# A change to a kernel

A Trainium2 kernel in Tile. Each change is traced through the code before it is run; then its result is given, and at the end why.

## The inputs

From the reference program:

~~~python
D_MODEL = 1024
BATCH = 1
SEQ = 512
DEPTH = 1
HEAD_DIM = 64
FOX_HEADS = 8
MOBA_HEADS = 8
FOX_WIDTH = FOX_HEADS * HEAD_DIM
MOBA_WIDTH = MOBA_HEADS * HEAD_DIM
ROPE_DIM = HEAD_DIM // 4
ROPE_THETA = 500000.0
FOX_Q_BLOCK = 128
FOX_FORGET_BIAS = 2.0
MOBA_BLOCK = 256
MOBA_TOPK = 3
MOBA_Q_CHUNK = 32
RMS_EPS = 1e-6
IN_SPLITS = (FOX_WIDTH, FOX_WIDTH, FOX_WIDTH, FOX_WIDTH,
             MOBA_WIDTH, MOBA_WIDTH, MOBA_WIDTH, MOBA_WIDTH,
             D_MODEL, D_MODEL, FOX_HEADS)
IN_WIDTH = 4 * FOX_WIDTH + 4 * MOBA_WIDTH + 2 * D_MODEL + FOX_HEADS
kernel_name = "fox_moba_gated_hybrid"
_drawn_inputs = setup_inputs
def setup_inputs(seed: int = 0) -> dict:
    key = jax.random.key(seed)
    ks = jax.random.split(key, 12)
    f32 = jnp.float32
    x = jax.random.normal(ks[0], (BATCH, SEQ, D_MODEL), f32)
    norm_g = 1.0 + 0.02 * jax.random.normal(ks[1], (DEPTH, D_MODEL), f32)
    w_in = jax.random.normal(ks[2], (DEPTH, D_MODEL, IN_WIDTH), f32) * D_MODEL ** -0.5
    b_f = FOX_FORGET_BIAS + 0.1 * jax.random.normal(ks[3], (DEPTH, FOX_HEADS), f32)
    b_gate = 0.02 * jax.random.normal(ks[4], (DEPTH, 2, D_MODEL), f32)
    fox_q_g = 1.0 + 0.02 * jax.random.normal(ks[5], (DEPTH, HEAD_DIM), f32)
    fox_k_g = 1.0 + 0.02 * jax.random.normal(ks[6], (DEPTH, HEAD_DIM), f32)
    moba_q_g = 1.0 + 0.02 * jax.random.normal(ks[7], (DEPTH, HEAD_DIM), f32)
    moba_k_g = 1.0 + 0.02 * jax.random.normal(ks[8], (DEPTH, HEAD_DIM), f32)
    w_fox = jax.random.normal(ks[9], (DEPTH, FOX_WIDTH, D_MODEL), f32) * FOX_WIDTH ** -0.5
    w_moba = jax.random.normal(ks[10], (DEPTH, MOBA_WIDTH, D_MODEL), f32) * MOBA_WIDTH ** -0.5
    w_out = jax.random.normal(ks[11], (DEPTH, D_MODEL, D_MODEL), f32) * D_MODEL ** -0.5
    return {"x": x, "norm_g": norm_g, "w_in": w_in, "b_f": b_f, "b_gate": b_gate,
            "fox_q_g": fox_q_g, "fox_k_g": fox_k_g, "moba_q_g": moba_q_g,
            "moba_k_g": moba_k_g, "w_fox": w_fox, "w_moba": w_moba, "w_out": w_out}
def setup_inputs(seed=0):
    import zlib
    import numpy as np
    out = dict(_drawn_inputs(seed))
    spreads = {}
    factors = {'norm_g': 8.0,
     'b_f': 6.431,
     'b_gate': 8.0,
     'fox_q_g': 8.0,
     'fox_k_g': 8.0,
     'moba_q_g': 8.0,
     'moba_k_g': 8.0}
    for name, (base, spread) in spreads.items():
        noise = np.random.default_rng([zlib.crc32(name.encode()), seed]).standard_normal(out[name].shape)
        drawn = base * np.exp(spread * noise) if base else spread * noise
        out[name] = __import__('jax').numpy.asarray(drawn.astype(out[name].dtype))
    for name, factor in factors.items():
        out[name] = (out[name] * factor).astype(out[name].dtype)
    return out
~~~

## The kernel

This version passes the check below. Parts that the changes do not touch are left out, as marked.

~~~python
from contextlib import ExitStack
import concourse.bass as bass
import concourse.tile as tile
from concourse import mybir
from concourse._compat import with_exitstack
F32 = mybir.dt.float32
F32R = mybir.dt.float32r
F16 = mybir.dt.float16
AF = mybir.ActivationFunctionType
OP = mybir.AluOpType
AX = mybir.AxisListType
P = 128
S = 512
D = 1024
NT = S // P
KT = D // P
HD = 64
CW = 256
EPS = 1e-6
PSC = 16384.0
NEG = -3.0e38
WARM = 9
WR = 4
C_NG, C_BG, C_FQ, C_FK, C_MQ, C_MK, C_BF, C_GQ, C_GK, C_END = 0, 8, 24, 25, 26, 27, 28, 36, 52, 68
@with_exitstack
def fox_moba_kernel(ctx: ExitStack, tc, xT, x, w_in, w_fl, w_fox, w_moba, w_out, cst, rope, out):
    nc = tc.nc
    V, A, G, T = nc.vector, nc.scalar, nc.gpsimd, nc.tensor
    con = ctx.enter_context(tc.tile_pool(name="con", bufs=1))
    sb = ctx.enter_context(tc.tile_pool(name="sb", bufs=1))
    dr = ctx.enter_context(tc.tile_pool(name="dr", bufs=1, space=bass.MemoryType.DRAM))
    ps = ctx.enter_context(tc.tile_pool(name="ps", bufs=1, space=bass.MemoryType.PSUM))
    stage = {}
    def enter(name):
        if stage:
            stage.pop("guard").__exit__(None, None, None)
        stage["guard"] = tc.tile_pool(name=name, bufs=1, reuse_waits="tile")
        stage["pool"] = stage["guard"].__enter__()
    def t2(tag, bufs, name, shape=(P, 512), dt=F32):
        pool = stage["pool"] if tag in ("qs", "ys") else sb
        return pool.tile(list(shape), dt, name=name, tag=tag, bufs=bufs)
    def pst(tag, bufs, name):
        return ps.tile([P, 512], F32, name=name, tag=tag, bufs=bufs)
    def pj(name):
        return pst("pj", 2, name)
    def tp(name):
        return pst("tp", 3, name)
    XT, RAW = {}, {}
    def first_loads():
        def xt(eng, k):
            XT[k] = t2("y", 15, f"xt{k}")
            eng.dma_start(out=XT[k], in_=xT[:, k, :])
        def w(k0, k1):
            j = k0 // 2
            if j not in RAW:
                RAW[j] = sb.tile([P, 4, CW], F32, name=f"wr_qk{j}", tag="wr", bufs=WR)
            for c, nm in enumerate(("fqa", "fka")):
                nc.sync.dma_start(out=RAW[j].rearrange("p (k c) w -> p k c w", c=2)[:, k0 - 2 * j:k1 - 2 * j, c, :],
                                  in_=w_in[COLS[nm] // CW, :, k0:k1, :])
        nc.scalar.dma_start(out=cs, in_=cst)
        AFTER = {0: ((0, 1),), 1: ((1, 2), (2, 3)), 2: ((3, 4),), 3: ((4, 6),), 5: ((6, 8),)}
# ... lines 62 to 66 left out
    COLS = {}
# ... lines 68 to 76 left out
    cs = con.tile([P, C_END], F32, name="cs")
    rp = con.tile([P, NT, 32], F32, name="rp")
    wfl = con.tile([P, KT, 8], F32, name="wfl")
    def col(c, n=1):
        return cs[:, c:c + n]
    ident = con.tile([P, P], F32, name="ident")
    mask = con.tile([P, 512], F32, name="mask")
    enter("start")
    first_loads()
    triU = stage["pool"].tile([P, P], F32, name="triU")
    ones = stage["pool"].tile([P, P], F32, name="ones")
# ... lines 88 to 91 left out
    A.activation(wsc, wsc, AF.Square)
    wps = pst("tp", 3, "warm_ps")
    for i in range(WARM):
        T.matmul(wps.rearrange("p (n c) -> p n c", c=P), warm, warm[:, None, :].to_broadcast([P, 4, P]), start=True, stop=True)
    G.memset(ones, 1.0)
    G.affine_select(ident, ones, pattern=[[1, P]], compare_op=OP.is_equal, fill=0.0,
# ... lines 98 to 103 left out
    def last_on(engine):
        return next(i for i in reversed(nc.cur_bb.bb.instructions) if i.engine == engine)
    def behind(engine=mybir.EngineType.DVE):
        return tc.issue_after(last_on(engine))
    Gh = con.tile([P, KT, S], F32R, name="Gh")
    Gl = con.tile([P, KT, S], F32R, name="Gl")
    Z = {}
    def split_x(*ks):
        for k in ks:
            Z[k] = [stage["pool"].tile([P, S], F32R, name=f"Z{hl}{k}") for hl in "hl"]
            for c in (slice(0, 256), slice(256, S)) if k == 0 else (slice(0, S),):
                xt = XT[k][:, c]
                zh, zl = (z[:, c] for z in Z[k])
                A.activation(zh, xt, AF.Copy, scale=col(C_NG + k))
                with behind():
                    V.scalar_tensor_tensor(zl, xt, col(C_NG + k), zh.bitcast(F32), op0=OP.mult, op1=OP.subtract)
    chunks = {}
    def split(src, n, name, half=False):
        hi = sb.tile([P, 4, 264], F32R, name=f"wh_{name}", tag="wh", bufs=4)
        lo = sb.tile([P, 4, 264], F32R, name=f"wl_{name}", tag="wl", bufs=4)
        A.activation(hi[:, :, 0:n], src, AF.Copy)
        for eng, q in ((V, slice(0, 2)), (G, slice(2, 4))) if half else ((V, slice(0, 4)),):
            eng.tensor_tensor(out=lo[:, q, 0:n], in0=src[:, q], in1=hi[:, q, 0:n].bitcast(F32), op=OP.subtract)
        return hi, lo
    def load_fl(name, c0, hf):
        raw = sb.tile([P, 4, CW], F32, name=f"wr_{name}{hf}", tag="qk", bufs=4)
        nc.sync.dma_start(out=raw, in_=w_in[c0 // CW, :, 4 * hf:4 * hf + 4, :])
        hi, lo = split(raw, CW, f"{name}{hf}")
        f = wfl[:, 4 * hf:4 * hf + 4, :]
        A.activation(hi[:, :, CW:264], f, AF.Copy)
        V.tensor_tensor(out=lo[:, :, CW:264], in0=f, in1=hi[:, :, CW:264].bitcast(F32), op=OP.subtract)
        chunks.setdefault(name, []).append((hi, lo))
    def first_split(j, pieces):
        wide = "p (k c) -> p k c"
        raw = RAW[j].rearrange("p a b -> p (a b)").rearrange(wide, c=512)
        hi, lo = (sb.tile([P, 4, 264], F32R, name=f"w{q}_qk{j}", tag=f"w{q}", bufs=4)
                  .rearrange("p a b -> p (a b)")[:, 0:1024].rearrange(wide, c=512) for q in "hl")
        for ks, c, on_v, xs in pieces:
# ... lines 142 to 148 left out
            split_x(*xs)
        chunks.setdefault("qk", []).append((hi, lo))
    def joint():
        banks = [pst(tag, 2 if tag == "pj" else 3, f"qk_{i}") for i, tag in enumerate(("pj", "pj", "lg", "lg"))]
        for kk in range(KT):
            hi, lo = (w[:, kk % 2] for w in chunks["qk"][kk // 2])
            zh, zl = Z[kk]
            for c in (slice(0, CW), slice(CW, 512)) if kk < 2 else (slice(0, 512),):
                for t in range(NT):
                    st = slice(t * P, (t + 1) * P)
                    for i, (z, w) in enumerate(((zh, hi), (zh, lo), (zl, hi))):
                        T.matmul(banks[t][:, c], z[:, st], w[:, c], start=(kk == 0 and c.start == 0 and i == 0),
                                 stop=(kk == KT - 1 and i == 2), skip_group_check=True)
        return banks
    HALF = [False]
    loads, preps, first_prep = [], [], {}
    done = {"loads": 0, "preps": 0}
    def pump(i):
        while True:
            j = done["loads"]
            if j < len(loads) and (j < WR or loads[j - WR][1] < done["preps"] - loads[j][2]):
                loads[j][0]()
                done["loads"] += 1
            elif done["preps"] < len(preps) and done["preps"] <= i + 3:
                preps[done["preps"]]()
                done["preps"] += 1
            else:
                return
    def stream(name):
# ... lines 178 to 187 left out
        for hf in range(cnt):
            raw = {}
            def load(hf=hf, raw=raw):
                raw[0] = sb.tile([P, 4, CW], F32, name=f"wr_{name}{hf}", tag="wr", bufs=WR)
                (nc.gpsimd if soft else nc.sync).dma_start(out=raw[0], in_=w[n, :, 4 * hf:4 * hf + 4, :])
            def prep(hf=hf, raw=raw):
                chunks.setdefault(name, []).append(split(raw[0], CW, f"{name}{hf}", HALF[0] and name[1] in "qkvz"))
            loads.append((load, len(preps), int(soft)))
            preps.append(prep)
    ms2 = con.tile([P, NT, 2], F32, name="ms2")
    mm = con.tile([P, NT], F32, name="mm")
    r = con.tile([P, NT], F32, name="r")
    e2 = con.tile([P, NT], F32, name="e2")
    mh = con.tile([P, 8], F32, name="mh")
    def x_stats():
        G.memset(mh, -0.5)
        for t in range(NT):
            for hf in range(2):
                xt = t2("u", 4, f"x{t}{hf}") if t == NT - 1 else t2("y", 15, f"x{t}{hf}")
                nc.sync.dma_start(out=xt, in_=x[t * P:(t + 1) * P, hf * 512:(hf + 1) * 512])
                A.activation(xt, xt, AF.Square, accum_out=ms2[:, t, hf:hf + 1])
        V.tensor_add(mm, ms2[:, :, 0], ms2[:, :, 1])
        V.tensor_scalar(mm, mm, 1.0 / D, EPS, op0=OP.mult, op1=OP.add)
        V.tensor_scalar(e2, mm, EPS, None, op0=OP.mult)
        G.tensor_tensor(out=r, in0=mm, in1=mh[:, :NT], op=OP.pow)
    rbc = stage["pool"].tile([P, S], F32, name="rbc")
    def norm_row():
        p = pst("lg", 3, "p_rbc")
        for t in range(NT):
            T.transpose(p[:, t * P:(t + 1) * P], r[:, t:t + 1].to_broadcast([P, P]), ident)
        A.activation(rbc, p, AF.Copy)
    def normalise(*ks):
        for k in ks:
            V.scalar_tensor_tensor(XT[k], XT[k], col(C_NG + k), rbc, op0=OP.mult, op1=OP.mult)
            A.activation(Gh[:, k, :], XT[k], AF.Copy)
            V.tensor_tensor(out=Gl[:, k, :], in0=XT[k], in1=Gh[:, k, :].bitcast(F32), op=OP.subtract)
    HT = S // 2
    S_dram = [dr.tile([P, 4, 2, HT], F32, name=f"s_dram{i}") for i in range(2)]
    S_AT = {"S3": (0, 0), "S2": (0, 1), "S1": (1, 0), "S4": (1, 1)}
    SB = []
    def make_sums(k):
        a, b = XT[k], XT[k + 4]
        f0, f1 = (t2("y", 15, "sum_f") for _ in range(2))
        s3, s2, s1, s4 = f0[:, 0:HT], f0[:, HT:S], f1[:, 0:HT], f1[:, HT:S]
        for o, x, y, op in ((s3, a[:, 0:HT], a[:, HT:S], OP.subtract), (s1, a[:, HT:S], b[:, HT:S], OP.add),
                            (s2, s1, a[:, 0:HT], OP.subtract), (s4, b[:, 0:HT], s2, OP.subtract)):
            V.tensor_tensor(out=o, in0=x, in1=y, op=op)
        def store():
            for d, f in zip(S_dram, (f0, f1)):
                G.dma_start(out=d[:, k], in_=f.rearrange("p (s t) -> p s t", t=HT))
        return store
    def load_sums():
        for i in range(2):
            lo, hi = (stage["pool"].tile([P, 4, 2, HT], F32R, name=f"S{i}{hl}") for hl in "lh")
            SB.append([hi, lo])
            nc.gpsimd.dma_start(out=SB[i][1].bitcast(F32), in_=S_dram[i])
    def split_sum(what):
        i, j = S_AT[what]
        hi, lo = (x[:, :, j] for x in SB[i])
        A.activation(hi, lo.bitcast(F32), AF.Copy)
        V.tensor_tensor(out=lo, in0=lo.bitcast(F32), in1=hi.bitcast(F32), op=OP.subtract)
    def left(what, k):
        if what[0] == "S":
            i, j = S_AT[what]
            return [x[:, k, j] for x in SB[i]]
        t, kk = int(what[1]) - 1, 4 * (int(what[2]) - 1) + k
        return [x[:, kk, t * HT:(t + 1) * HT] for x in (Gh, Gl)]
    QN, VT = {}, {}
    xf = con.tile([P, NT, 8], F32, name="xf")
    def mm3(o, pairs, lo_first=False):
        n = len(pairs)
        for i, (a, b) in enumerate(pairs):
            T.matmul(o, a, b, start=(i == 0), stop=(i == n - 1))
    def unit_mm(p, name, t, hfs=(0, 1), first=True, last=True):
        n = CW
        for hf in hfs:
            hi, lo = chunks[name][hf]
            for k in range(4):
                kk = 4 * hf + k
                st = slice(t * P, (t + 1) * P)
                T.matmul(p[:, :n], Gh[:, kk, st], hi[:, k, :n], start=(kk == 0), stop=False)
                T.matmul(p[:, :n], Gh[:, kk, st], lo[:, k, :n], start=False, stop=False)
                T.matmul(p[:, :n], Gl[:, kk, st], hi[:, k, :n], start=False, stop=(kk == KT - 1))
    def evac_qk(p, name, t):
        if name not in QN:
            QN[name] = sb.tile([P, NT, CW], F32, name=f"qn_{name}", tag="qk", bufs=4)
        A.activation(QN[name][:, t, :], p[:, :CW], AF.Copy)
        if t % 2:
            norm_qk(name, slice(t - 1, t + 1))
            if name[0] == "m":
                do_rope(name, slice(t - 1, t + 1))
    def norm_qk(name, ts):
        qn = QN[name][:, ts, :]
        sq = t2("u", 4, "sq", (P, 2, CW))
        ss = sb.tile([P, 2, 4], F32, name="ss", tag="ss", bufs=4)
        ff = sb.tile([P, 2, 4], F32, name="ff", tag="ff", bufs=4)
        A.activation(sq, qn, AF.Square)
        V.tensor_reduce(out=ss, in_=sq.rearrange("p t (h d) -> p t h d", d=HD), axis=AX.X, op=OP.add)
        if name in ("fqa", "fka"):
            V.scalar_tensor_tensor(ss, ss, 1.0 / HD, e2[:, ts, None].to_broadcast([P, 2, 4]), op0=OP.mult, op1=OP.add)
        else:
            V.tensor_scalar(ss, ss, 1.0 / HD, EPS, op0=OP.mult, op1=OP.add)
        f2 = ff.rearrange("p t h -> p (t h)")
        G.tensor_tensor(out=f2, in0=ss.rearrange("p t h -> p (t h)"), in1=mh, op=OP.pow)
        q3 = qn.rearrange("p t (h d) -> p (t h) d", d=HD)
        G.tensor_tensor(out=q3, in0=q3, in1=f2[:, :, None].to_broadcast([P, 8, HD]), op=OP.mult)
    ones4 = con.tile([4, P], F32, name="ones4")
    V.memset(ones4, 1.0)
    VS, SV = {}, {}
    def evac_v(p, name, t):
        if not t:
            both = sb.tile([P, 2, NT * CW], F32, name=f"v_{name}", tag="v", bufs=2)
            VS[name] = both[:, 0, :].rearrange("p (t c) -> p t c", c=CW)
            VT[name] = both[:, 1, :].bitcast(F16).rearrange("p (t h d) -> p t h d", h=4, d=P)
        v = VS[name][:, t, :]
        if name == "fva":
            rt = r[:, t:t + 1]
            A.activation(v, p[:, :CW], AF.Copy, scale=rt)
            V.scalar_tensor_tensor(xf[:, t, :], p[:, CW:264], rt, col(C_BF, 8), op0=OP.mult, op1=OP.add)
            return
        A.activation(v, p[:, :CW], AF.Copy)
        if t == NT - 1:
            split_v(name)
    def split_v(name):
        mx, m4, dg = (sb.tile([n, c], F32, name=f"{nm}_{name}", tag=nm, bufs=2)
                      for nm, n, c in (("vmx", P, 4), ("vm4", 4, 2), ("vdg", 4, 4)))
        sv = SV[name] = sb.tile([P, 4], F32, name=f"sv_{name}", tag="sv", bufs=2)
        vs = VS[name].rearrange("p t (h d) -> p h t d", d=HD)
        V.tensor_reduce(out=mx, in_=vs, axis=AX.XY, op=OP.max, apply_absolute_value=True)
        p = tp("p_mx")
        T.transpose(p[:4, :P], mx, ident)
        V.tensor_reduce(out=m4[:, 0:1], in_=p[:4, :P], axis=AX.X, op=OP.max)
        V.tensor_scalar(m4[:, 1:2], m4[:, 0:1], 1.0e-30, 1.0 / PSC, op0=OP.max, op1=OP.mult)
        V.reciprocal(m4[:, 0:1], m4[:, 1:2])
        V.tensor_scalar(dg, ident[:4, :4], m4[:, 0:1], None, op0=OP.mult)
        T.matmul(p[:, P:P + 4], ones4, dg, start=True, stop=True)
        V.tensor_copy(sv, p[:, P:P + 4])
        for h in range(4):
            hi, lo = (VT[name][:, :, h, q * HD:(q + 1) * HD] for q in range(2))
            A.activation(hi, vs[:, h], AF.Copy, scale=sv[:, h:h + 1])
            V.scalar_tensor_tensor(lo, vs[:, h], sv[:, h:h + 1], hi, op0=OP.mult, op1=OP.subtract)
    CA = {}
    def rope_tables():
        nc.sync.dma_start(out=rp, in_=rope)
        for nm, c in (("mq", C_GQ), ("mk", C_GK)):
            tab = con.tile([P, NT, 32], F32, name=f"tab_{nm}")
            g = col(c, 16)
            G.tensor_tensor(out=tab[:, :, 0:16], in0=rp[:, :, 0:16],
                            in1=g[:, None, :].to_broadcast([P, NT, 16]), op=OP.mult)
            G.tensor_tensor(out=tab[:, :, 16:24], in0=rp[:, :, 16:24],
                            in1=g[:, None, 8:16].to_broadcast([P, NT, 8]), op=OP.mult)
            G.tensor_tensor(out=tab[:, :, 24:32], in0=rp[:, :, 24:32],
                            in1=g[:, None, 0:8].to_broadcast([P, NT, 8]), op=OP.mult)
            CA[nm] = tab
    def do_rope(name, ts):
        qn = QN[name][:, ts, :].rearrange("p t (h d) -> p t h d", d=HD)
        tab = CA[name[:2]]
        ra = stage["pool"].tile([P, 2, 4, 16], F32, name="ra", tag="ra", bufs=2)
        rb = stage["pool"].tile([P, 2, 4, 16], F32, name="rb", tag="rb", bufs=1)
        G.tensor_tensor(out=ra, in0=qn[:, :, :, 0:16],
                        in1=tab[:, ts, None, 0:16].to_broadcast([P, 2, 4, 16]), op=OP.mult)
        G.tensor_tensor(out=rb[:, :, :, 0:8], in0=qn[:, :, :, 8:16],
                        in1=tab[:, ts, None, 16:24].to_broadcast([P, 2, 4, 8]), op=OP.mult)
        G.tensor_tensor(out=rb[:, :, :, 8:16], in0=qn[:, :, :, 0:8],
                        in1=tab[:, ts, None, 24:32].to_broadcast([P, 2, 4, 8]), op=OP.mult)
        G.tensor_tensor(out=qn[:, :, :, 0:16], in0=ra, in1=rb, op=OP.add)
    def first_v(name, tags, at, then):
# ... lines 355 to 368 left out
    def unit(name, t):
        def go():
            p = pj(f"pj_{name}{t}")
            unit_mm(p, name, t)
            if name[1] == "v":
                evac_v(p, name, t)
            else:
                evac_qk(p, name, t)
        return go
    def tr_mm(p, name, c):
        cc = slice(c * P, (c + 1) * P)
        for hf in range(2):
            hi, lo = chunks[name][hf]
            for k in range(4):
                kk = 4 * hf + k
                gh, gl = Z[kk] if name[0] == "f" else (Gh[:, kk, :], Gl[:, kk, :])
                T.matmul(p, hi[:, k, cc], gh, start=(kk == 0), stop=False)
                T.matmul(p, hi[:, k, cc], gl, start=False, stop=False)
                T.matmul(p, lo[:, k, cc], gh, start=False, stop=(kk == KT - 1))
    ZS = {}
    def unit_z(name, c):
        def go():
            p = (tp if name == "fzb" else pj)(f"pz_{name}{c}")
            tr_mm(p, name, c)
            z = t2("y", 15, f"zs_{name}{c}")
            s = t2("y", 15, "sg") if name == "mzb" else t2("u", 4, "sg")
            if name[0] == "f":
                V.tensor_tensor(out=z, in0=p, in1=rbc, op=OP.mult)
                A.activation(s, z, AF.Tanh, scale=0.5)
                V.scalar_tensor_tensor(z, s, 1.0, z, op0=OP.add, op1=OP.mult)
            else:
                A.activation(s, p, AF.Tanh, scale=0.5)
                V.scalar_tensor_tensor(z, s, 1.0, p, op0=OP.add, op1=OP.mult)
            ZS[name[0], 2 * (name[2] == "b") + c] = z
        return go
    LR = con.tile([64, S], F32R, name="LR")
    KLt, Q2t = {}, {}
    def zero_kl():
        for o in range(2):
            Q2t[o] = stage["pool"].tile([P, S], F32R, name=f"Q2{o}")
        for b in range(2):
            for o in range(2):
                KLt.setdefault(o, []).append(stage["pool"].tile([P, S], F32R, name=f"KL{o}{b}"))
        for o in range(2):
            rows = slice(HD, P) if o == 0 else slice(0, HD)
            for tl in KLt[o] + [Q2t[o]]:
                G.memset(tl[rows, :].bitcast(F32), 0.0)
    FG = []
    def forget_exp():
        f2 = xf.rearrange("p t h -> p (t h)")
        FG.extend(stage["pool"].tile([P, NT * 8], F32, name=f"fg_{i}") for i in range(7))
        na, e = FG[:2]
        V.tensor_scalar(na, f2, -1.0, None, op0=OP.mult)
        V.tensor_tensor(out=na, in0=na, in1=f2, op=OP.min)
        A.activation(e, na, AF.Exp)
    def forget():
# ... lines 425 to 427 left out
        pre = stage["pool"].tile([P, NT, 8], F32, name="fg_pre")
        V.tensor_scalar(d, e, 2.0, None, op0=OP.add)
        V.reciprocal(d, d)
        V.tensor_tensor(out=s, in0=e, in1=d, op=OP.mult)
        V.tensor_tensor(out=s2, in0=s, in1=s, op=OP.mult)
        V.tensor_scalar(acc, s2, 1.0 / 17, None, op0=OP.mult)
        for k in (15, 13, 11, 9, 7, 5, 3):
            V.scalar_tensor_tensor(acc, acc, 1.0 / k, s2, op0=OP.add, op1=OP.mult)
        V.scalar_tensor_tensor(acc, acc, 1.0, s, op0=OP.add, op1=OP.mult)
        V.tensor_scalar(lf, f2, 0.0, None, op0=OP.min)
        V.scalar_tensor_tensor(lf, acc, -2.0, lf, op0=OP.mult, op1=OP.add)
        l3 = lf.rearrange("p (t h) -> p t h", h=8)
        V.memset(pre[:, 0, :], 0.0)
        for t in range(1, NT):
            V.tensor_tensor(out=pre[:, t, :], in0=pre[:, t - 1, :], in1=l3[:, t - 1, :], op=OP.add)
        return lambda: forget_sums(lf, pre)
    def forget_sums(lf, pre):
        n = NT * 8
        pc = tp("p_c")
        T.matmul(pc[:, :n], triU, lf, start=True, stop=False)
        T.matmul(pc[:, :n], ones, pre.rearrange("p t h -> p (t h)"), start=False, stop=True)
        c8 = stage["pool"].tile([P, NT, 8], F32, name="c8")
        ch = stage["pool"].tile([P, NT, 8], F32R, name="ch")
        cl = stage["pool"].tile([P, NT, 8], F32R, name="cl")
        V.tensor_scalar(c8, pc[:, :n].rearrange("p (t h) -> p t h", h=8), 8.0, None, op0=OP.mult)
        V.tensor_copy(ch, c8)
        V.tensor_tensor(out=cl, in0=c8, in1=ch.bitcast(F32), op=OP.subtract)
# ... lines 455 to 458 left out
        V.tensor_copy(c4[:, :, 24:32], cl.bitcast(F32))
        V.tensor_scalar(c4[:, :, 32:40], ch.bitcast(F32), -1.0, None, op0=OP.mult)
        V.tensor_scalar(c4[:, :, 40:48], cl.bitcast(F32), -1.0, None, op0=OP.mult)
        return lambda: forget_rows(c4)
    def forget_rows(c4):
        pl = tp("p_LR")
        for t in range(NT):
            T.transpose(pl[:64, t * P:(t + 1) * P], c4[:, t, :], ident)
        A.activation(LR, pl[:64, :], AF.Copy)
    def moba_begin():
        for o in range(2):
            rows = slice(HD, HD + 32) if o == 0 else slice(0, 32)
            for tl in KLt[o]:
                G.memset(tl[rows, :].bitcast(F32), 0.0)
    Y = {}
    mkn = con.tile([P, 16, 4], F32, name="negm")
    rs = con.tile([P, 16, 4], F32, name="rsum")
    ri = con.tile([P, 16, 4], F32, name="rinv")
    R_dram = dr.tile([16, NT, P], F32, name="r_dram")
    def attn_group(br, half, gq, gk):
# ... lines 479 to 483 left out
        st = {}
        def Tr(pr):
            def go():
                pq, pk = tp("p_qT"), tp("p_kT")
                for t in range(NT):
                    T.transpose(pq[:, t * P:(t + 1) * P], qn[:, t, pr * P:(pr + 1) * P], ident)
                for t in range(NT):
                    T.transpose(pk[:, t * P:(t + 1) * P], kn[:, t, pr * P:(pr + 1) * P], ident)
                for o in range(2):
                    h = 2 * pr + o
                    me, ot = (slice(0, HD), slice(HD, P)) if o == 0 else (slice(HD, P), slice(0, HD))
                    qs = t2("qs", 4, "QS", dt=F32R)
                    kh = t2("qs", 4, "KH", dt=F32R)
                    kl = KLt[o][pr]
                    A.activation(qs[me, :], pq[me, :], AF.Copy, scale=gq[me, :])
                    V.scalar_tensor_tensor(qs[ot, :], pq[me, :], gq[me, :], qs[me, :].bitcast(F32),
                                           op0=OP.mult, op1=OP.subtract)
                    A.activation(kh[me, :], pk[me, :], AF.Copy, scale=gk[me, :])
                    if direct:
                        A.activation(kh[ot, :], pk[me, :], AF.Copy, scale=gk[me, :])
                    else:
                        nc.scalar.dma_start(out=kh[ot, :].bitcast(F32), in_=kh[me, :].bitcast(F32))
                    V.scalar_tensor_tensor(kl[me, :], pk[me, :], gk[me, :], kh[me, :].bitcast(F32),
                                           op0=OP.mult, op1=OP.subtract)
                    q2 = qs
                    if fox:
                        q2 = Q2t[o]
                        lr = slice(HD, HD + 4) if o == 0 else slice(0, 4)
                        hh = hb + h
                        nc.sync.dma_start(out=q2[lr, :].bitcast(F32), in_=LR[hh:32:8, :].bitcast(F32))
                        nc.sync.dma_start(out=kl[lr, :].bitcast(F32), in_=LR[32 + hh:64:8, :].bitcast(F32))
                        if direct:
                            V.tensor_copy(q2[me, :], qs[me, :].bitcast(F32))
                        else:
                            nc.scalar.dma_start(out=q2[me, :].bitcast(F32), in_=qs[me, :].bitcast(F32))
                    st[h] = (qs, kh, kl, q2)
            return go
        def Aa(h):
            def go():
                qs, kh, kl, q2 = st[h]
                hh = hb + h
                ths = {}
                for both in ((0, 2), (1,), (3,)):
                    n = P * sum(i + 1 for i in both)
                    pt = pst("lg", 3, "lg")
                    c = 0
                    for i in both:
                        m = P * (i + 1)
                        lg = pt[:, c:c + m]
                        qt = slice(i * P, (i + 1) * P)
                        T.matmul(lg, qs[:, qt], kh[:, :m], start=True, stop=False)
                        T.matmul(lg, q2[:, qt], kl[:, :m], start=False, stop=True)
                        V.tensor_tensor_reduce(lg, lg, mask[:, 512 - m:512], -0.125, 3.0e38,
                                               op0=OP.add, op1=OP.min, accum_out=mkn[:, hh, i:i + 1])
                        A.activation(lg, lg, AF.Exp, bias=mkn[:, hh, i:i + 1], scale=-1.0,
                                     accum_out=rs[:, hh, i:i + 1])
                        c += m
                    ph = stage["pool"].tile([P, 2, n], F16, name=f"h{both[0]}", tag=f"h{both[0]}", bufs=1)
                    th = stage["pool"].tile([P, 2, n // P, P], F16, name=f"t{both[0]}", tag=f"t{both[0]}", bufs=3)
                    A.activation(ph[:, 0, :], pt[:, :n], AF.Copy, scale=PSC)
                    V.scalar_tensor_tensor(ph[:, 1, :], pt[:, :n], PSC, ph[:, 0, :], op0=OP.mult, op1=OP.subtract)
                    nc.sync.dma_start_transpose(out=th.rearrange("p q j t -> p (q j) t"), in_=ph.rearrange("p q n -> p (q n)"))
                    for i in both:
                        ths[i] = th[:, :, (1 if i == 2 else 0):, :]
                st[h] = ths
                if h % 2:
                    inverse_sums(h // 2)
                if h == 3:
                    sums_in(0)
            return go
        def inverse_sums(pr):
            h0 = hb + 2 * pr
            sums = rs[:, h0:h0 + 2, :]
            V.tensor_tensor(out=sums, in0=sums, in1=SV[f"{br}v{half}"][:, 2 * pr:2 * pr + 2, None].to_broadcast([P, 2, NT]),
                            op=OP.mult)
            V.reciprocal(ri[:, h0:h0 + 2, :], sums)
        def sums_out(pr):
            h0 = hb + 2 * pr
            p = tp("p_ri")
            T.transpose(p[:8, :P], ri[:, h0:h0 + 2, :].rearrange("p h t -> p (h t)"), ident)
            rt = sb.tile([8, P], F32, name="rinv_t", tag="rinv_t", bufs=1)
            A.activation(rt, p[:8, :P], AF.Copy, scale=0.5 / PSC)
            A.dma_start(out=R_dram[h0:h0 + 2].rearrange("h t p -> (h t) p"), in_=rt)
        def sums_in(pr):
            rb = st["r", pr] = (t2("u", 4, "rinv_bc") if last and pr else
                                stage["pool"].tile([P, S], F32, name="rinv_bc", tag="rinv_bc", bufs=1))
            for o in range(2):
                A.dma_start(out=rb[o * HD:(o + 1) * HD, :],
                            in_=R_dram[hb + 2 * pr + o].rearrange("t p -> (t p)").partition_broadcast(HD))
        def Bb(h):
            def go():
                ths, vt = st[h], VT[f"{br}v{half}"]
                o = h % 2
                pv = tp("pv")
                for i in range(NT):
                    qt = slice(i * P, (i + 1) * P)
                    for j in range(i + 1):
                        vj = vt[:, j, h, :]
                        hi, lo = (ths[i][:, q, j, :] for q in range(2))
                        with behind(mybir.EngineType.PE) if not i else ExitStack():
                            T.matmul(pv[:, qt], vj, hi, start=(j == 0), stop=False, skip_group_check=True)
                        T.matmul(pv[:, qt], vj, lo, start=False, stop=(j == i), skip_group_check=True)
                pr = h // 2
                if o == 0:
                    st["y", pr] = t2("u", 4, "ypair") if last and pr else t2("ys", 1, "ypair")
                y = st["y", pr]
                me, ot = (slice(0, HD), slice(HD, P)) if o == 0 else (slice(HD, P), slice(0, HD))
                sh = t2("u", 4, "ysh")
                A.activation(sh[me, :], pv[ot, :], AF.Copy)
                V.tensor_tensor(out=y[me, :], in0=pv[me, :], in1=sh[me, :], op=OP.add)
                if o == 0:
                    sums_out(pr)
                elif pr:
                    sums_in(1)
            return go
        def Yp(pr):
            def go():
                y = st["y", pr]
                gp = 2 * (half == "b") + pr
                yh = t2("y", 15, f"yh{br}{gp}", dt=F32R)
                yl = t2("y", 15, f"yl{br}{gp}", dt=F32R)
                zr = st["r", pr]
                G.tensor_tensor(out=zr, in0=ZS[br, gp], in1=zr, op=OP.mult)
                V.tensor_tensor(out=y, in0=y, in1=zr, op=OP.mult)
                A.activation(yh, y, AF.Copy)
                V.tensor_tensor(out=yl, in0=y, in1=yh.bitcast(F32), op=OP.subtract)
                Y[br, gp] = (yh, yl)
            return go
        return {"Tr": [Tr(0), Tr(1)], "A": [Aa(h) for h in range(4)], "B": [Bb(h) for h in range(4)], "Y": [Yp(0), Yp(1)]}
    FS, MG = {}, {}
    def br_mm(p, name, br, c):
        hi, lo = chunks[name][0]
        cc = slice(c * P, (c + 1) * P)
        for k in range(4):
            yh, yl = Y[br, k]
            T.matmul(p, hi[:, k, cc], yh, start=(k == 0), stop=False)
            T.matmul(p, hi[:, k, cc], yl, start=False, stop=False)
            T.matmul(p, lo[:, k, cc], yh, start=False, stop=(k == 3))
    def unit_f(i, c):
        def go():
            j = 2 * i + c
            p = pj(f"pf{j}")
            br_mm(p, f"wf{i}", "f", c)
            if j == 0:
                f = sb.tile([P, 4, S], F32, name="f03", tag="v", bufs=2)
                FS[0], FS[1] = f[:, 0:2, :], f[:, 2:4, :]
            elif j in (4, 6):
                FS[j // 2] = sb.tile([P, 2, S], F32, name=f"f{j}", tag="qk", bufs=4)
            A.activation(FS[i][:, c, :], p, AF.Copy)
        return go
    SG = {}
    PRODUCTS = (("A11", 1), ("A12", 2), ("S3", 3), ("S2", 1), ("S1", 1), ("A22", 3), ("S4", 1))
    groups = {}
    def group(name):
# ... lines 638 to 640 left out
        R, B = {}, {}
        base = len(preps)
        def sub(o, a, b):
            V.tensor_tensor(out=o, in0=a, in1=b, op=OP.subtract)
        def load(key, nm, hf):
            def go():
                R[key] = sb.tile([P, 4, CW], F32, name=f"wr_{nm}{hf}", tag="wr", bufs=WR)
                nc.sync.dma_start(out=R[key], in_=w_in[COLS[nm] // CW, :, 4 * hf:4 * hf + 4, :])
            return go
        def prep(n):
            def go():
                if n == 2:
                    sub(R["11"], R["12"], R["11"])
                    sub(R["12"], R["22"], R["12"])
                elif n == 3:
                    sub(R["12"], R["22"], R["11"])
                elif n == 5:
                    sub(R["21"], R["21"], R["12"])
                key = ("11", "21", "12", "12", "11", "21", "22")[n]
                B[n] = split(R[key], CW, f"{name}{n}")
            return go
        for key, nm, hf, last in (("11", wa, 0, 4), ("21", wa, 1, 5), ("12", wb, 0, 5), ("22", wb, 1, 6)):
            loads.append((load(key, nm, hf), base + last, 0))
        preps.extend(prep(n) for n in range(7))
        def product(n):
            what, b = PRODUCTS[n]
            if n < 3:
                st[b] = pst(("pj", "tp", "tp")[b - 1], (2, 3, 3)[b - 1], f"pb{b}_{name}")
            p = st[b]
            hi, lo = B[n]
            for c in range(2):
                o = p[:, c * HT:(c + 1) * HT]
                cc = slice(c * P, (c + 1) * P)
                for k in range(4):
                    lh, ll = left(what, k)
                    T.matmul(o, hi[:, k, cc], lh, start=(n < 3 and c == 0 and k == 0), stop=False,
                             skip_group_check=True)
                    T.matmul(o, hi[:, k, cc], ll, start=False, stop=False, skip_group_check=True)
                    T.matmul(o, lo[:, k, cc], lh, start=False, stop=(k == 3), skip_group_check=True)
        def two(a):
            return a.rearrange("p (c t) -> p c t", t=HT)
        def keep(n, b):
            st["e", n] = stage["pool"].tile([P, S], F32, name=f"e{n}_{name}", tag="e", bufs=3)
            A.activation(st["e", n], st[b], AF.Copy)
        def add(u, half, n, b):
            V.tensor_tensor(out=u[:, :, half * HT:(half + 1) * HT], in0=two(st[b]), in1=two(st["e", n]), op=OP.add)
        def evac(n):
            if n == 0:
                if ga or i == 0:
                    u = [sb.tile([P, 2, S], F32, name=f"u{name}{q}", tag="qk", bufs=4) for q in range(2)]
                else:
                    v4 = sb.tile([P, 4, S], F32, name=f"u{name}", tag="v", bufs=2)
# ... lines 693 to 722 left out
        def unit(n):
            def go():
                product(n)
                evac(n)
            return go
        groups[name] = [unit(n) for n in range(7)]
    def unit_m(i, c):
        def go():
            merge_a(i, c)
            merge_b(i, c)
        return go
    def merge_a(i, c):
        if True:
            j = 2 * i + c
            p = pj(f"pm{j}")
            br_mm(p, f"wm{i}", "m", c)
            u = SG[i][:, c, :]
            V.tensor_tensor(out=u, in0=p, in1=u, op=OP.mult)
            V.tensor_tensor(out=u, in0=u, in1=FS[i][:, c, :], op=OP.add)
    def merge_b(i, c):
        if True:
            j = 2 * i + c
            u = SG[i][:, c, :]
            n = HT if j < 4 else S
            tiles = [stage["pool"].tile([P, S], F32R, name=f"mg{j}{q}", tag="mg", bufs=6) if i % 2
                     else t2("y", 15, f"mg{j}{q}", dt=F32R) for q in range(n // HT)]
            mh_, ml_ = (tiles[0][:, 0:HT], tiles[0][:, HT:S]) if j < 4 else tiles
            A.activation(mh_, u[:, 0:n], AF.Copy)
            V.tensor_tensor(out=ml_, in0=u[:, 0:n], in1=mh_.bitcast(F32), op=OP.subtract)
            MG[j] = (mh_, ml_)
    O_AT = {"S3": (0, HT), "S1": (0, 0), "S2": (4, 0), "S4": (4, HT)}
    def so(what, hl):
        k, c = O_AT[what]
        return (Gh, Gl)[hl][:, k:k + 4, c:c + HT]
    SF = {}
    def sum_o(m, what):
        a, b = SG[m], SG[m + 2]
        x, y, op = {"S1": (a[:, :, HT:S], b[:, :, HT:S], OP.add), "S2": (SF.get((m, "S1")), a[:, :, 0:HT], OP.subtract),
                    "S4": (b[:, :, 0:HT], SF.get((m, "S2")), OP.subtract),
                    "S3": (a[:, :, 0:HT], a[:, :, HT:S], OP.subtract)}[what]
        f = SF[m, what] = stage["pool"].tile([P, S], F32, name=f"so_{what}{m}", tag="sf", bufs=4).rearrange("p (k t) -> p k t", t=HT)
        V.tensor_tensor(out=f, in0=x, in1=y, op=op)
    def parts_o(m, what):
        f = SF[m, what]
        hi, lo = (so(what, q)[:, 2 * m:2 * m + 2, :] for q in range(2))
        A.activation(hi, f, AF.Copy)
        V.tensor_tensor(out=lo, in0=f, in1=hi.bitcast(F32), op=OP.subtract)
    O_PRODUCTS = (("A11", "11", 1), ("A12", "21", 2), ("S4", "22", 4), ("S3", "T3", 3), ("S2", "T2", 1),
                  ("S1", "T1", 1), ("A22", "T4", 3))
    def group_o():
        R, B, b, e = {}, {}, {}, {}
        base = len(preps)
        def src(key, c):
            k0, n0 = 4 * (int(key[0]) - 1) + 2 * c, 2 * (int(key[1]) - 1)
            return w_out[n0:n0 + 2, :, k0:k0 + 2, :].rearrange("n p k c -> p n (k c)")
        def wide(t):
            return t.rearrange("p a b -> p (a b)")[:, 0:1024]
        def dst(key, c):
            return wide(R[key, c]).rearrange("p (n k) -> p n k", n=2)
        def load(key, c, pool=sb):
            tag, bufs = ("wr", WR) if pool is sb else ("wx", 4)
            R[key, c] = pool.tile([P, 4, CW], F32, name=f"wr_o{key}{c}", tag=tag, bufs=bufs)
            nc.sync.dma_start(out=dst(key, c), in_=src(key, c))
        def minus(key, c, plus):
            A.activation(R[key, c], R[key, c], AF.Copy, scale=-1.0)
            G.dma_start(out=dst(key, c), in_=src(plus, c), accum_op=OP.add)
        def sub(key, c, x, y):
            V.tensor_tensor(out=wide(R[key, c]), in0=wide(R[x, c]), in1=wide(R[y, c]), op=OP.subtract)
        def prep(n, c):
            def go():
                key = ("11", "21", "22", "12", "22", "11", "21")[n]
                if (n, c) == (2, 0):
                    hi, lo = (stage["pool"].tile([P, 4, CW], F32R, name=f"w{q}_o{n}{c}") for q in "hl")
                else:
                    hi, lo = (sb.tile([P, 4, 264], F32R, name=f"w{q}_o{n}{c}", tag=f"w{q}", bufs=4) for q in "hl")
                A.activation(wide(hi), wide(R[key, c]), AF.Copy)
                V.tensor_tensor(out=wide(lo), in0=wide(R[key, c]), in1=wide(hi).bitcast(F32), op=OP.subtract)
                B[n, c] = [wide(t).rearrange("p (n k c) -> p n k c", n=2, c=CW) for t in (hi, lo)]
                if n == 0:
                    minus("11", c, "12")
            return go
        for key in ("11", "21"):
            for c in range(2):
                loads.append((lambda key=key, c=c: load(key, c), base + 13, 0))
        groups["prep"] = lambda n, cs=(0, 1): [prep(n, c)() for c in cs]
        def late_loads():
            for key in ("22", "12"):
                for c in range(2):
                    load(key, c, stage["pool"])
            for c in range(2):
                minus("12", c, "22")
        def left_o(what, k, t):
            if what[0] == "S":
                return [so(what, q)[:, k, t * P:(t + 1) * P] for q in range(2)]
            t0 = HT * (int(what[1]) - 1) + t * P
            return [z[:, t0:t0 + P] for z in MG[4 * (int(what[2]) - 1) + k]]
        def product(n):
            what, _, at = O_PRODUCTS[n]
            new = at not in b
            if new:
                b[at] = [pst(tg, nb, f"po{at}{t}") for t, (tg, nb) in enumerate(
                    {1: (("lg", 3), ("lg", 3)), 2: (("tp", 3), ("tp", 3)), 3: (("pj", 2), ("pj", 2), ("tp", 3)),
                     4: (("tp", 3), ("lg", 3))}[at])]
            for t, c in ((0, slice(0, 2)),) + (((1, slice(0, 1)), (1, slice(1, 2))) if at == 3 else ((1, slice(0, 2)),)):
                o = b[at][t + c.start].rearrange("p (n c) -> p n c", n=2)[:, 0:c.stop - c.start, :]
                for k in range(4):
                    hi, lo = B[n, k // 2]
                    gh, gl = left_o(what, k, t)
                    r = k % 2
                    T.matmul(o, gh, hi[:, c, r, :], start=(new and k == 0), stop=False, skip_group_check=True)
                    T.matmul(o, gh, lo[:, c, r, :], start=False, stop=False, skip_group_check=True)
                    T.matmul(o, gl, hi[:, c, r, :], start=False, stop=(k == 3), skip_group_check=True)
        def keep(at, tq, cq):
            e[at] = sb.tile([P, 2, S], F32, name=f"eo{at}", tag="qk", bufs=4)
            for t in range(2):
                if at == 3 and t:
                    for c in range(2):
                        A.activation(e[at][:, t, c * CW:(c + 1) * CW], b[at][t + c][:, :CW], AF.Copy)
                else:
                    A.activation(e[at][:, t, :], b[at][t], AF.Copy)
                t0 = tq * HT + t * P
                G.dma_start(out=e[at][:, t, :], in_=x[t0:t0 + P, cq * 512:(cq + 1) * 512], accum_op=OP.add)
        def result(bb, ee, tq, cq, parts=1):
            for t in range(2):
                o = t2("u", 4, "ot")
                t0 = tq * HT + t * P
                n = 512 // (parts if t else 1)
                for c in range(0, 512, n):
                    V.tensor_tensor(out=o[:, c:c + n], in0=b[bb][t + 1][:, :n] if c else b[bb][t][:, :n], in1=e[ee][:, t, c:c + n], op=OP.add)
                    eng = nc.scalar if c == 0 else nc.sync
                    eng.dma_start(out=out[t0:t0 + P, cq * 512 + c:cq * 512 + c + n], in_=o[:, c:c + n])
# ... lines 854 to 870 left out
        groups["product"], groups["evac"] = product, evac
        groups["sub"] = lambda *key: [sub(key[0], c, *key[1:]) for c in range(2)]
        groups["WO"] = late_loads
    order = ["fqa", "fka", "fva", "fza", "fzb", "fqb", "fkb", "fvb", "mqa", "mka", "mva", "mza", "mqb", "mkb", "mvb", "mzb", "wf0", "wf1", "wf2", "wf3",
             "GA0", "GA1", "GB0", "wm0", "wm2",
             "GB1", "wm1", "wm3", "WO"]
    for nm in order[3:]:
        stream(nm)
    def units(name):
        k = name[:2]
        if k[0] == "G":
            return groups[name]
        if k == "wf":
            return [unit_f(int(name[2]), c) for c in range(2)]
        if k == "wm":
            i = int(name[2])
            return [unit_m(i, c) if i % 2 == 0 else (lambda c=c: merge_a(i, c)) for c in range(2)]
        if k[1] == "z":
            return [unit_z(name, c) for c in range(2)]
        return [unit(name, t) for t in range(4)]
    def filler(names):
        res = []
        for nm in names:
            for n, u in enumerate(units(nm)):
                def go(i=first_prep[nm] + (n if nm[0] == "G" else 0), u=u):
                    pump(i)
                    u()
                res.append(go)
        return res
    def inter(a, b):
        n, m = len(a), len(b)
        ia = ib = 0
        while ia < n or ib < m:
            if ib >= m or (ia < n and ia * m <= ib * n):
                a[ia]()
                ia += 1
            else:
                b[ib]()
                ib += 1
    def seq(names):
        for u in filler(names):
            u()
    k0, k1, wide = slice(0, 1), slice(1, 2), slice(0, 512)
    first_split(0, [(k, c, not c.start, () if c.start else (k.start,)) for k in (k0, k1) for c in (slice(0, CW), slice(CW, 512))])
    first_split(1, ((k0, wide, False, (2,)), (k1, wide, False, (3,))))
    for j in range(2, 4):
        first_split(j, ((slice(0, 2), wide, False, (2 * j, 2 * j + 1)),))
    nc.sync.dma_start(out=wfl, in_=w_fl)
    for hf in range(2):
        load_fl("fva", COLS["fva"], hf)
    b1 = joint()
    x_stats()
    for t in range(NT):
        evac_qk(b1[t], "fqa", t)
        evac_qk(b1[t][:, CW:512], "fka", t)
    b2 = first_v("fva", (("tp", 3), ("tp", 3), ("tp", 3), ("lg", 3)), 5, norm_row)
    for t in range(NT):
        evac_v(b2[t], "fva", t)
# ... lines 929 to 945 left out
    plan = (("f", "a", C_FQ, C_FK, ["fkb", "fvb", "mqa"]),
            ("f", "b", C_FQ, C_FK, ["mka", "mva", "mza"]),
            ("m", "a", C_MQ, C_MK, ["mqb", "mkb", "mvb"]),
            ("m", "b", C_MQ, C_MK, ["mzb", "wf0", "wf1", "wf2", "wf3"]))
    old, new = {}, attn_group("f", "a", col(C_FQ), col(C_FK))
    new["Tr"][0]()
    for n in range(4):
        nxt = {}
        def following(n=n, nxt=nxt):
            br, half, cq, ck = plan[n + 1][:4]
            if n == 1:
                moba_begin()
            nxt.update(attn_group(br, half, col(cq), col(ck)))
            nxt["Tr"][0]()
        fill = (fq[2:] if n == 0 else []) + filler(plan[n][4])
        if n == 0:
            for k in range(4):
                store = []
                def with_sums(u=fill[3 * k + 2], k=k, store=store):
                    u()
                    with behind():
                        store.append(make_sums(k))
                def with_store(u=fill[3 * k + 3], store=store):
                    u()
                    store[0]()
                fill[3 * k + 2], fill[3 * k + 3] = with_sums, with_store
        (A0, A1, A2, A3), (B0, B1, B2, B3), (Y0, Y1) = (new[k] for k in "ABY")
        if n == 0:
            body = [A0, A1, new["Tr"][1], A2, B0, A3, B1, Y0]
        else:
            body = [A0, old["B"][2], A1, old["B"][3], old["Y"][1], new["Tr"][1], A2, B0, A3, B1, Y0]
        if n < 3:
            inter(body + [following], fill)
        else:
            F = iter(fill)
            for u in (A0, F, old["B"][2], A1, F, old["B"][3], old["Y"][1], new["Tr"][1], A2, F, B0, A3, F, F, B1, Y0,
                      F, F, F, B2, F, F, B3):
                (next(F) if u is F else u)()
        old, new = new, nxt
    enter("gates")
    load_sums()
    fill = filler(["GA0", "GA1", "GB0"])
    for n, u in enumerate(fill):
        if not n:
            split_sum("S3")
        u()
        if n < 3:
            split_sum(("S2", "S1", "S4")[n])
        if n == 2:
            old["Y"][1]()
    seq(["wm0", "wm2", "GB1"])
    enter("end")
    groups["WO"]()
    prep, product, evac, sub, result = (groups[k] for k in ("prep", "product", "evac", "sub", "out"))
    m1, m3 = filler(["wm1"]), filler(["wm3"])
    if True:
        m1[0]()
        prep(0)
        m1[1]()
# ... lines 1005 to 1051 left out
        evac(6)
    stage.pop("guard").__exit__(None, None, None)
def _layout(inputs):
    import numpy as np
# ... lines 1056 to 1062 left out
    cst[:, C_FQ] = np.tile(a["fox_q_g"].reshape(HD), 2)
    cst[:, C_FK] = np.tile(a["fox_k_g"].reshape(HD), 2)
    for c, cg, nm in ((C_MQ, C_GQ, "moba_q_g"), (C_MK, C_GK, "moba_k_g")):
        g = a[nm].reshape(HD)
        cst[:, c] = np.tile(np.concatenate([np.ones(16, f), g[16:]]), 2)
        cst[:, cg:cg + 16] = g[None, :16]
    cst[:, C_BF:C_BF + 8] = a["b_f"].reshape(1, 8)
    inv = (f(500000.0) ** (-np.arange(0, 8, dtype=f) * f(2.0) / f(16))).astype(f)
    ang = (np.arange(S, dtype=f)[:, None] * inv[None, :]).astype(f)
    cos, sin = np.cos(ang).astype(f), np.sin(ang).astype(f)
    tab = np.concatenate([cos, cos, -sin, sin], axis=1)
    rope = tab.reshape(NT, P, 32).transpose(1, 0, 2)
    def pack(w):
        k, n = w.shape[0] // P, w.shape[1] // CW
        return w.reshape(k, P, n, CW).transpose(2, 1, 0, 3)
# ... lines 1078 to 1084 left out
_OUTS = [((S, D), "float32")]
def kernel(**inputs):
# ... lines 1087 to 1093 left out
    for name, a in _layout(inputs).items():
        arrays[f"in_{name}_dram"] = a
        args.append(nc.dram_tensor(f"in_{name}_dram", a.shape, _mybir.dt.from_np(a.dtype), kind="ExternalInput").ap())
    for i, (shape, dtype) in enumerate(_OUTS):
        dt = _mybir.dt.from_np(_np.dtype(dtype))
        args.append(nc.dram_tensor(f"out_{i}_dram", shape, dt, kind="ExternalOutput").ap())
    with _tile.TileContext(nc, schedule_with_timeline_sim=True) as tc:
        fox_moba_kernel(tc, *args)
    r = _run(nc, [arrays], core_ids=[0])
    return r.results[0]["out_0_dram"].reshape(1, S, D)
~~~

## The check

Each version is built for the chip and then run in the instruction-level simulator with its race detector on. The run must end, and the outputs must be finite and agree with the reference within bounds. A version can fail by a data race, a semaphore race, a deadlock, NaN or inf, wrong values, a read of memory that it has not written, or a refusal by the build. The simulator fills memory that was never written with NaN and refuses most reads of bytes that still belong to an earlier tile. Tile gives a tile its slot at its first write; tiles of one tag take their slots in the order in which the code first writes them, while other ready work may be reordered; a deadlock over slots is found when the kernel is built. The race detector takes semaphore waits and drains, with what follows from them, as order. Queue order serves between TensorE's matmuls and transposes, except in the row-tile case below; on another engine it does not order a compute instruction's write after an earlier compute instruction's read, whatever the distance. It also counts as data races, when nothing orders them, two engines on one PSUM bank and 32-partition quadrant, reads included; two matmuls from different row tiles of one tiling mode into one bank and quadrant; and two Pool instructions in which different Q7 cores both read or both write the same 16 partitions, the cores being counted from each operand's start partition. A wait on an engine's compute instruction covers its earlier compute instructions. Most reads of SBUF or PSUM bytes last written under another tensor's name are refused, padding included.

## Change 1, to the kernel above

~~~diff
--- before.py
+++ after.py
@@ -293,7 +293,7 @@
         G.tensor_tensor(out=q3, in0=q3, in1=f2[:, :, None].to_broadcast([P, 8, HD]), op=OP.mult)
     ones4 = con.tile([4, P], F32, name="ones4")
     V.memset(ones4, 1.0)
-    VS, SV = {}, {}
+    VS, SV, later = {}, {}, []
     def evac_v(p, name, t):
         if not t:
             both = sb.tile([P, 2, NT * CW], F32, name=f"v_{name}", tag="v", bufs=2)
@@ -314,14 +314,19 @@
         sv = SV[name] = sb.tile([P, 4], F32, name=f"sv_{name}", tag="sv", bufs=2)
         vs = VS[name].rearrange("p t (h d) -> p h t d", d=HD)
         V.tensor_reduce(out=mx, in_=vs, axis=AX.XY, op=OP.max, apply_absolute_value=True)
+        later.append(lambda: scale_v(name, mx, m4, dg, sv, vs))
+    def scale_v(name, mx, m4, dg, sv, vs):
         p = tp("p_mx")
         T.transpose(p[:4, :P], mx, ident)
         V.tensor_reduce(out=m4[:, 0:1], in_=p[:4, :P], axis=AX.X, op=OP.max)
         V.tensor_scalar(m4[:, 1:2], m4[:, 0:1], 1.0e-30, 1.0 / PSC, op0=OP.max, op1=OP.mult)
         V.reciprocal(m4[:, 0:1], m4[:, 1:2])
         V.tensor_scalar(dg, ident[:4, :4], m4[:, 0:1], None, op0=OP.mult)
-        T.matmul(p[:, P:P + 4], ones4, dg, start=True, stop=True)
-        V.tensor_copy(sv, p[:, P:P + 4])
+        later.append(lambda: parts_v(name, dg, sv, vs))
+    def parts_v(name, dg, sv, vs):
+        p = tp("p_sv")
+        T.matmul(p[:, :4], ones4, dg, start=True, stop=True)
+        V.tensor_copy(sv, p[:, :4])
         for h in range(4):
             hi, lo = (VT[name][:, :, h, q * HD:(q + 1) * HD] for q in range(2))
             A.activation(hi, vs[:, h], AF.Copy, scale=sv[:, h:h + 1])
@@ -894,7 +899,10 @@
             for n, u in enumerate(units(nm)):
                 def go(i=first_prep[nm] + (n if nm[0] == "G" else 0), u=u):
                     pump(i)
+                    step = later.pop(0) if later else None
                     u()
+                    if step:
+                        step()
                 res.append(go)
         return res
     def inter(a, b):
@@ -978,7 +986,7 @@
             inter(body + [following], fill)
         else:
             F = iter(fill)
-            for u in (A0, F, old["B"][2], A1, F, old["B"][3], old["Y"][1], new["Tr"][1], A2, F, B0, A3, F, F, B1, Y0,
+            for u in (A0, F, old["B"][2], lambda: later.pop(0)(), A1, F, old["B"][3], old["Y"][1], new["Tr"][1], A2, F, B0, A3, F, F, B1, Y0,
                       F, F, F, B2, F, F, B3):
                 (next(F) if u is F else u)()
         old, new = new, nxt
~~~

### Trace

1. The diff, hunk by hunk.
- Hunk 1: adds the Python list `later`; no device buffer.
- Hunk 2: cuts `split_v` in three. `split_v` keeps the `tile()` calls (tags vmx, vm4, vdg, sv, bufs 2) and the reduce into `mx`; `scale_v` holds `tp("p_mx")`, the transpose, `m4`, `dg`; `parts_v` takes a new `tp("p_sv")`, the matmul into `p[:, :4]`, the copy into `sv` and the hi/lo writes of `VT[name]`.
- Hunk 3: each filler unit pops one entry of `later` before `u()` and runs it after.
- Hunk 4: in the n == 3 list one more `later.pop(0)()` between `old["B"][2]` and `A1`.

2. What has to hold. Tile derives its dependencies from trace order. So `parts_v(name)` must be traced before `inverse_sums` reads `SV[f"{br}v{half}"]` (in `Aa`, `if h % 2`, first at A1) and before `Bb` reads `vt[:, j, h, :]`. `SV[name]` is bound in `split_v`, so no KeyError arises; a late write would show as a read of unwritten bytes. The pop precedes `u()`, so an entry appended during unit k runs after unit k+1, and its successor after unit k+2.

3. Unit counts. `units`: q, k, v give 4 each; z gives 2; wf gives 2.

4. fva. `evac_v` returns early for `name == "fva"`, so its `split_v` call is not among the printed lines. Lines 929 to 945 are left out, and with them that call, the definition of `fq` and any filler units run there. The printed lines give only a worst case: the entry for fva is still queued when n = 0 starts. The with_sums loop indexes `fill[3*3+3]` = `fill[12]`, so fill has at least 13 entries; `filler(["fkb","fvb","mqa"])` gives 12, and `fq[2:]` adds the rest, 2 if fq is the four fqb units. Then a has 8 + 1 = 9 entries, m = 14. `inter` takes `a[ia]` when `ia*m <= ib*n`: A0 at ib = 0; A1 needs 14 <= 9·ib, ib = 2. Two fill units b0, b1 precede A1: scale_v after b0, parts_v after b1. Even in the worst case `sv` for fva is written before A1's `inverse_sums(0)`, provided those two are filler units. With m = 13, 13 <= 9·ib also gives ib = 2.

5. fvb, n = 0. With m = 14: b0-1 fqb, b2-5 fkb, b6-9 fvb, b10-13 mqa. `split_v("fvb")` is traced in b9 (t = 3); scale_v after b10, parts_v after b11. The wrappers `with_sums`/`with_store` call the original `go`, so the pops remain. The first readers in `attn_group` are in n = 1 (A1). Four mqa units follow fvb whatever the length of fq, so the list is empty on leaving n = 0.

6. mva, n = 1. fill = mka (0-3), mva (4-7), mza (8-9). split in b7, scale after b8, parts after b9, the last unit. The reader is group m-a, A1 of n = 2. `following` of n = 1 traces `moba_begin()`, which clears rows of `KLt`, and `Tr[0]`, which touches qn and kn. Lines 479 to 483 of attn_group are left out; the printed uses of `VT` and `SV` are reached only from `go` bodies.

7. mvb, n = 2. fill = mqb, mkb, mvb; split in b11, the last unit, leaving one entry. n = 3 runs: A0 (h = 0, no `inverse_sums`); F = first mzb unit pops scale_v("mvb"), runs it, which appends parts_v; `old["B"][2]`; the new lambda pops parts_v and runs it; A1 then reads `SV["mvb"][:, 0:2]`. The list holds exactly one entry at the lambda, so `pop(0)` does not raise. Without the lambda parts_v would follow the second F, after A1; hunk 4 closes that. Later F units find `later` empty.

8. Slots of tag v (bufs 2). Does the delay form a cycle? v_fva, v_fvb fill both. v_mva is first written at b4 of n = 1: a has 12 entries, m = 10; `old B3` is a[3], needing 30 <= 12·ib, ib = 3, so fva's last reader precedes b4, as before the change. v_mvb (b8 of n = 2) needs v_fvb, last read by `old B3` in n = 2 at 36 <= 12·ib, ib = 3. `f03` in wf0 needs v_mva, freed by `old["B"][3]` before the third F. The first write to `both` stays in `evac_v`; only the second half's writes move later, still ahead of every reader by steps 4 to 7.

9. Tags sv, vmx, vm4, vdg (bufs 2). sv_mva is first written after b9 of n = 1 and needs sv_fva, last read at A3 of n = 0. sv_mvb needs sv_fvb, last read at A3 of n = 1. First writes keep the order fva, fvb, mva, mvb, and each predecessor's readers are traced earlier. No slot waits on later work.

10. Tag tp (bufs 3), one more tile per v. Among printed users, each `tp` tile is written and fully read inside one unit: `Tr` holds two, `Bb` holds `pv` then `p_ri`, and `p_mx`, `p_sv` are each consumed two lines after their write. At each step's point all earlier tp tiles have their readers traced. The b2 banks of `first_v` (three tp) must be drained before fva's steps; `evac_v(b2[t], "fva", t)` is traced for all t before line 929. `forget_sums` and `forget_rows` take `pc`, `pl` and read them in the same call.

11. The new matmul. `T.matmul(p[:, :4], ones4, dg, start=True, stop=True)`: K = 4, M = 128, N = 4, output [128, 4] fp32 in a bank of its own, with the first flag set so stale bits are cleared. `V.tensor_copy(sv, p[:, :4])` reads exactly the written columns on all 128 partitions. `dg` is written in full by `V.tensor_scalar(dg, ident[:4, :4], ...)` one step earlier. The Trainium skill, in "PSUM — Partial Sum Buffer", says two engines on one bank and quadrant collide; here PE writes and VectorE reads the same tile, a read-after-write that Tile orders, and no other tile shares the bank. Values are computed as before.

12. Neighbours. `last_on` in `with_sums` now finds the VectorE op of a step as last instruction, and `behind(PE)` in `Bb` may find the `p_sv` matmul; both are earlier-traced instructions, so the added edges point backward and form no cycle. No waits are removed.

13. Weighing. No printed line shows a fault. The riskiest access is A1's read of `SV["mvb"]` at n = 3, closed by `lambda: later.pop(0)()` placed before `A1`. The remaining exposure is fva's queue entry in the lines left out, which the count in step 4 covers if `fq[2:]` are filler units, and a slot cycle through rescheduling. The forecast is a pass.

Verdict before the run: it passes the check (chance of passing: 82 in 100).

### Result

The version passed the check. It also gave the right result on a Trainium2 chip.

## Why change 1 passed

A near version read memory that it had not written, or went out of bounds:

~~~text
RuntimeError: Attempt to read data for sbuf tensor sv_mvb_3096 (id: 426) accessed memory that's potentially conflicting with
  - sv_fvb_1460 (line 314, id: 225)
~~~

From that version to this one:

~~~diff
--- before.py
+++ after.py
@@ -987,5 +987,5 @@
         else:
             F = iter(fill)
-            for u in (A0, F, old["B"][2], A1, F, old["B"][3], old["Y"][1], new["Tr"][1], A2, F, B0, A3, F, F, B1, Y0,
+            for u in (A0, F, old["B"][2], lambda: later.pop(0)(), A1, F, old["B"][3], old["Y"][1], new["Tr"][1], A2, F, B0, A3, F, F, B1, Y0,
                       F, F, F, B2, F, F, B3):
                 (next(F) if u is F else u)()
~~~

The change postpones the write of `sv` by up to two filler units, and Tile draws its dependencies from trace order, so `parts_v(name)` has to be traced before `inverse_sums` reads `SV[f"{br}v{half}"]`. This rule comes from the code and from the check's refusal of bytes that still belong to an earlier tile.

The tightest case is mvb. `mvb` is last in `["mqb", "mkb", "mvb"]`, so `split_v("mvb")` runs in the final unit of n = 2 and leaves one entry. At n = 3 only one `F` precedes `A1`; it runs `scale_v`, which queues `parts_v`. The added `lambda: later.pop(0)()` runs `parts_v` before `A1`, whose `if h % 2` calls `inverse_sums`.

Without the lambda, `V.tensor_copy(sv, p[:, :4])` follows the second `F`, after `A1`. Tag sv has `bufs=2`, and the message shows `sv_mvb` lying over `sv_fvb`: the read met the older tile's bytes. It names the tensors, not the instruction; among the printed lines, the only read of `sv_mvb` traced before that copy is `V.tensor_tensor(out=sums, in0=sums, in1=SV[...])` for heads 0 and 1. On a chip those sums would likely be scaled by fvb's stale factors (not run). Before the change, `split_v` wrote mvb's `sv` inside `evac_v`, in the last filler unit of n = 2, ahead of the read by `inverse_sums` at `A1` of n = 3.

The trace in hindsight. The forecast was right. Step 7 decided it: one entry left after n = 2, `scale_v` in the first `F`, `parts_v` in the lambda before `A1`; the near version's message confirms its counterfactual. Step 10 is false in "`p_mx`, `p_sv` are each consumed two lines after their write": each is read on the very next line, by `V.tensor_reduce` and `V.tensor_copy`. Step 10 is also false in saying that every printed `tp` tile is written and read inside one unit: `product` in `group` takes a `tp` bank at n = 2 and accumulates into it again at n = 5; `later` is empty by then, so the verdict is not touched. Step 4, and the m = 14 numbering of step 5, rested on left-out lines (fva's `split_v` call, `fq`) and a guess at the length of `fq`. The pass settles the fva doubt and the slot-cycle doubt of step 13.

To carry over. When a write is deferred through a queue drained one entry per filler unit, count for each producer the units between its enqueue and its first reader in trace order; the producer that comes last in its list, here mvb, is the one to count first.
